# SGU gate and u projections moved onto the seven-product Winograd scheme with transposed outputs, and the spatial mixing woven between the products

A Trainium2 kernel in Tile, reviewed for correctness before it was run.

## The reference

~~~python
import math
import jax, jax.numpy as jnp
from jax import lax
import numpy as np
D_MODEL = 1024
BATCH = 1
SEQ = 512
DEPTH = 2
EXPAND = 2
BRANCH = EXPAND * D_MODEL
N_HEADS = 16
QK_HALF = 64
V_DIM = 2 * QK_HALF
QK_WIDTH = N_HEADS * 2 * QK_HALF
N_MIXERS = 2
CHUNK = 128
SGU_GROUPS = 16
SGU_GROUP_DIM = BRANCH // SGU_GROUPS
N_BUCKETS = 32
MAX_DISTANCE = 128
Q_BLOCK = 128
EPS = 1e-6
N_ATTN = (DEPTH + 1) // 2
N_SGU = DEPTH // 2
kernel_name = "hybrid_diffattn_chunked_sgu"
def rms_norm(x, g):
    xf = x.astype(jnp.float32)
    y = xf * lax.rsqrt(jnp.mean(xf * xf, axis=-1, keepdims=True) + EPS)
    return (y * g.astype(jnp.float32)).astype(x.dtype)
def t5_bucket(rel):
    n = jnp.maximum(-rel, 0)
    max_exact = N_BUCKETS // 2
    nf = jnp.maximum(n, 1).astype(jnp.float32)
    large = max_exact + (jnp.log(nf / max_exact) / math.log(MAX_DISTANCE / max_exact)
                         * (N_BUCKETS - max_exact)).astype(jnp.int32)
    large = jnp.minimum(large, N_BUCKETS - 1)
    return jnp.where(n < max_exact, n, large)
def diff_attention_branch(h, w_in, lq1, lk1, lq2, lk2, subln_g, rel_bias, lam_init):
    B, S, _ = h.shape
    proj = h @ w_in
    q = proj[..., :QK_WIDTH].reshape(B, S, N_HEADS, 2, QK_HALF)
    k = proj[..., QK_WIDTH:2 * QK_WIDTH].reshape(B, S, N_HEADS, 2, QK_HALF)
    v = proj[..., 2 * QK_WIDTH:2 * QK_WIDTH + BRANCH].reshape(B, S, N_HEADS, V_DIM)
    gate = proj[..., 2 * QK_WIDTH + BRANCH:]
    lam = (jnp.exp(jnp.sum(lq1.astype(jnp.float32) * lk1.astype(jnp.float32)))
           - jnp.exp(jnp.sum(lq2.astype(jnp.float32) * lk2.astype(jnp.float32))) + lam_init)
    q = q.transpose(3, 0, 2, 1, 4)
    k = k.transpose(3, 0, 2, 1, 4)
    v = v.transpose(0, 2, 1, 3)
    k1, k2 = k[0], k[1]
    nb = S // Q_BLOCK
    qb = q.reshape(2, B, N_HEADS, nb, Q_BLOCK, QK_HALF).transpose(3, 0, 1, 2, 4, 5)
    k_pos = jnp.arange(S, dtype=jnp.int32)
    scale = QK_HALF ** -0.5
    table = rel_bias.astype(jnp.float32)
    def block(args):
        i, q_i = args
        q_pos = i * Q_BLOCK + jnp.arange(Q_BLOCK, dtype=jnp.int32)
        rel = k_pos[None, :] - q_pos[:, None]
        bias = table[t5_bucket(rel)].transpose(2, 0, 1)
        causal = rel <= 0
        def probs(qq, kk):
            s = jnp.einsum('bhqd,bhkd->bhqk', qq, kk).astype(jnp.float32) * scale + bias
            s = jnp.where(causal, s, -jnp.inf)
            return jax.nn.softmax(s, axis=-1)
        a = probs(q_i[0], k1) - lam * probs(q_i[1], k2)
        return jnp.einsum('bhqk,bhkd->bhqd', a.astype(v.dtype), v)
    o = lax.map(block, (jnp.arange(nb, dtype=jnp.int32), qb))
    o = o.transpose(1, 0, 3, 2, 4).reshape(B, S, N_HEADS, V_DIM)
    o = rms_norm(o, subln_g) * (1.0 - lam_init)
    o = o.reshape(B, S, BRANCH)
    return o * jax.nn.silu(gate)
def spatial_gating_branch(h, w_in, v_gain, w_s, b_s):
    B, S, _ = h.shape
    proj = h @ w_in
    u = proj[..., :BRANCH]
    v = rms_norm(proj[..., BRANCH:2 * BRANCH], v_gain)
    gate = proj[..., 2 * BRANCH:]
    v = v.reshape(B, S // CHUNK, CHUNK, SGU_GROUPS, SGU_GROUP_DIM)
    causal = jnp.tril(jnp.ones((CHUNK, CHUNK), dtype=bool))
    w = jnp.where(causal[None], w_s, jnp.zeros((), w_s.dtype))
    y = jnp.einsum('gts,bcsgd->bctgd', w, v) + b_s.T[:, :, None]
    y = y.reshape(B, S, BRANCH)
    return u * y * jax.nn.silu(gate)
def setup_inputs(seed: int = 0) -> dict:
    key = jax.random.key(seed)
    ks = jax.random.split(key, 17)
    f32 = jnp.float32
    n = lambda k, shape, s: jax.random.normal(k, shape, f32) * s
    return {
        "x": n(ks[0], (BATCH, SEQ, D_MODEL), 1.0),
        "rel_bias": n(ks[1], (N_BUCKETS, N_HEADS), 0.5),
        "attn_norm": 1.0 + n(ks[2], (N_ATTN, D_MODEL), 0.02),
        "attn_w_in": n(ks[3], (N_ATTN, D_MODEL, 2 * QK_WIDTH + 2 * BRANCH), D_MODEL ** -0.5),
        "attn_lam_q1": n(ks[4], (N_ATTN, QK_HALF), 0.1),
        "attn_lam_k1": n(ks[5], (N_ATTN, QK_HALF), 0.1),
        "attn_lam_q2": n(ks[6], (N_ATTN, QK_HALF), 0.1),
        "attn_lam_k2": n(ks[7], (N_ATTN, QK_HALF), 0.1),
        "attn_subln": 1.0 + n(ks[8], (N_ATTN, V_DIM), 0.02),
        "attn_w_out": n(ks[9], (N_ATTN, BRANCH, D_MODEL), BRANCH ** -0.5),
        "sgu_norm": 1.0 + n(ks[10], (N_SGU, D_MODEL), 0.02),
        "sgu_w_in": n(ks[11], (N_SGU, D_MODEL, 3 * BRANCH), D_MODEL ** -0.5),
        "sgu_v_norm": 1.0 + n(ks[12], (N_SGU, BRANCH), 0.02),
        "sgu_w_s": n(ks[13], (N_SGU, SGU_GROUPS, CHUNK, CHUNK), CHUNK ** -0.5),
        "sgu_b_s": 1.0 + n(ks[14], (N_SGU, SGU_GROUPS, CHUNK), 0.02),
        "sgu_w_out": n(ks[15], (N_SGU, BRANCH, D_MODEL), BRANCH ** -0.5),
        "final_norm": 1.0 + n(ks[16], (D_MODEL,), 0.02),
    }
def reference(x, rel_bias, attn_norm, attn_w_in, attn_lam_q1, attn_lam_k1, attn_lam_q2,
              attn_lam_k2, attn_subln, attn_w_out, sgu_norm, sgu_w_in, sgu_v_norm, sgu_w_s,
              sgu_b_s, sgu_w_out, final_norm):
    for i in range(DEPTH):
        j = i // N_MIXERS
        if i % N_MIXERS == 0:
            lam_init = 0.8 - 0.6 * math.exp(-0.3 * i)
            h = rms_norm(x, attn_norm[j])
            y = diff_attention_branch(h, attn_w_in[j], attn_lam_q1[j], attn_lam_k1[j],
                                      attn_lam_q2[j], attn_lam_k2[j], attn_subln[j],
                                      rel_bias, lam_init)
            x = x + y @ attn_w_out[j]
        else:
            h = rms_norm(x, sgu_norm[j])
            y = spatial_gating_branch(h, sgu_w_in[j], sgu_v_norm[j], sgu_w_s[j], sgu_b_s[j])
            x = x + y @ sgu_w_out[j]
    return rms_norm(x, final_norm)
_drawn_inputs = setup_inputs
def setup_inputs(seed=0):
    import zlib
    import numpy as np
    out = dict(_drawn_inputs(seed))
    spreads = {}
    factors = {'attn_lam_k1': 3.421,
     'attn_lam_q2': 3.625,
     'attn_subln': 5.257,
     'sgu_norm': 3.438,
     'sgu_v_norm': 8.0,
     'sgu_b_s': 6.214,
     'final_norm': 2.856}
    for name, (base, spread) in spreads.items():
        noise = np.random.default_rng([zlib.crc32(name.encode()), seed]).standard_normal(out[name].shape)
        drawn = base * np.exp(spread * noise) if base else spread * noise
        out[name] = __import__('jax').numpy.asarray(drawn.astype(out[name].dtype))
    for name, factor in factors.items():
        out[name] = (out[name] * factor).astype(out[name].dtype)
    return out
~~~

## The kernel before

This version passed the check below.

~~~python
import math
from contextlib import ExitStack
import numpy as np
import concourse.bass as bass
import concourse.tile as tile
from concourse import mybir
from concourse.masks import make_identity
F32 = mybir.dt.float32
F32R = mybir.dt.float32r
I32 = mybir.dt.int32
AF = mybir.ActivationFunctionType
ALU = mybir.AluOpType
P = 128
D = 1024
S = 512
BR = 2048
NH = 16
HALF = 64
NB = S // P
KD = D // P
KB = BR // P
NBUCK = 32
MAXD = 128
EPS = 1e-6
LAM_INIT = 0.8 - 0.6 * math.exp(0.0)
NEG = -3.0e38
TLEN = 640
def bucket_onehot():
    n = (S - 1) - np.arange(TLEN)
    nn = np.maximum(n, 0)
    half = NBUCK // 2
    nf = np.maximum(nn, 1).astype(np.float32)
    large = half + (
        np.log(nf / np.float32(half)) / np.float32(math.log(MAXD / half)) * np.float32(NBUCK - half)
    ).astype(np.int32)
    large = np.minimum(large, NBUCK - 1)
    b = np.where(nn < half, nn, large)
    b = np.where(n < 0, NBUCK, b)
    oh = np.zeros((NBUCK + 1, TLEN), np.float32)
    oh[b, np.arange(TLEN)] = 1.0
    return oh
def build(ctx, tc, x, rel_bias, attn_norm, w_in, lq1, lk1, lq2, lk2, subln, w_out,
          sgu_norm, sgu_w_in, sgu_v_norm, sgu_w_s, sgu_b_s, sgu_w_out, final_norm, onehot, out):
    nc = tc.nc
    def pool(name, bufs, **kw):
        return ctx.enter_context(tc.tile_pool(name=name, bufs=bufs, **kw))
    const = pool("const", 1)
    wraw = pool("wraw", 3)
    wsp = pool("wsp", 3)
    act = pool("act", 1)
    small = pool("small", 3)
    psum = pool("psum", 8, space=bass.MemoryType.PSUM)
    dram = pool("dram", 1, space=bass.MemoryType.DRAM)
    def bank(name):
        return psum.tile([P, S], F32, tag="ps", name=name)
    def in_src(w, n0):
        return w[0, :, n0:n0 + 2 * P].rearrange("(k p) n -> p k n", p=P), [KD, 2 * P]
    def wide_src(w, c, n0):
        return w[0, c * S:(c + 1) * S, n0:n0 + S].rearrange("(k p) n -> p k n", p=P), [4, S]
    chunks = []
    def add_values(g):
        first = len(chunks)
        chunks.extend(wide_src(w_in, c, 2 * BR + g * S) for c in range(2))
        return first
    def add_pair(p):
        first = len(chunks)
        chunks.extend(in_src(w_in, base + p * 2 * P) for base in (0, BR))
        return first
    v_at, qk_at = {0: add_values(0)}, {0: add_pair(0)}
    gate_at = len(chunks)
    for c in range(NH // 2):
        chunks.append(in_src(w_in, 3 * BR + c * 2 * P))
    for p in range(1, NH // 2):
        qk_at[p] = add_pair(p)
        if p % 2 and p < NH // 2 - 1:
            v_at[p // 2 + 1] = add_values(p // 2 + 1)
    out_at = len(chunks)
    for m in range(2):
        for c in range(4):
            chunks.append(wide_src(w_out, c, m * S))
    sgu_at = len(chunks)
    for base, c in sorted(((base, c) for c in range(NH // 2) for base in (2 * BR, 0)),
                          key=lambda z: (z[1] - (z[0] > 0), z[0] == 0)):
        chunks.append(in_src(sgu_w_in, base + c * 2 * P))
    for m in range(2):
        for c in range(4):
            chunks.append(wide_src(sgu_w_out, c, m * S))
    raws, splits = {}, {}
    limit = [sgu_at]
    PIECES = 4
    def load(i):
        if i < limit[0] and i not in raws:
            src, shape = chunks[i]
            n = shape[0] // 2
            raws[i] = [wraw.tile([P, n, shape[1]], F32, tag="raw", name="raw") for _ in range(2)]
            m = n // (2 if i == 0 else 1)
            for h, raw in enumerate(raws[i]):
                for k in range(0, n, m):
                    nc.sync.dma_start(raw[:, k:k + m], src[:, h * n + k:h * n + k + m])
    def split(i, piece):
        if i >= limit[0]:
            return
        load(i)
        shape = chunks[i][1]
        if i not in splits:
            splits[i] = [wsp.tile([P] + shape, F32R, tag=t, name=t) for t in ("hi", "lo")] + [0]
        hi, lo, done = splits[i]
        if piece < done:
            return
        splits[i][2] = piece + 1
        n = shape[0] // PIECES
        sl = slice(piece * n, (piece + 1) * n)
        raw = raws[i][piece // 2][:, piece % 2 * n:(piece % 2 + 1) * n]
        nc.scalar.copy(hi[:, sl], raw)
        nc.vector.tensor_tensor(lo[:, sl], raw, hi[:, sl].bitcast(F32), ALU.subtract)
    class Chunk:
        def __init__(self, i, n):
            for p in range(PIECES):
                split(i, p)
            load(i + 1)
            load(i + 2)
            self.i, self.n, self.t = i, n, 0
            self.hi, self.lo = splits[i][0], splits[i][1]
        def tick(self):
            self.t += 1
            for p in range(PIECES):
                if self.t >= self.n * (p + 1) // (PIECES + 1):
                    split(self.i + 1, p)
    yT0 = act.tile([P, KB, S], F32, name="yT")
    xr = const.tile([P, NB, D], F32, name="xr")
    gb = yT0[:, 8:10, :].rearrange("p k n -> p (k n)")
    xv = x[0].rearrange("(b p) d -> p b d", p=P)
    grow = yT0[0:1, 0:2, :].rearrange("p k n -> p (k n)")
    nc.sync.dma_start(xr[:, 0, :], xv[:, 0, :])
    nc.scalar.dma_start(grow, attn_norm)
    load(0)
    for b in range(1, NB):
        nc.sync.dma_start(xr[:, b, :], xv[:, b, :])
    ones = const.tile([1, P], F32, name="ones")
    nc.vector.memset(ones, 1.0)
    for m in range(2):
        pg = bank("pg")
        nc.tensor.matmul(pg, lhsT=ones, rhs=grow[:, m * S:(m + 1) * S], start=True, stop=True)
        nc.scalar.copy(gb[:, m * S:(m + 1) * S], pg)
    ident = const.tile([P, P], F32, name="ident")
    make_identity(nc, ident)
    flip = const.tile([P, P], F32, name="flip")
    nc.vector.tensor_copy(flip, ident[:, ::-1])
    MAGIC = 1597463007.0 - 2.0 ** 22 - 2.0 ** 30
    def newton(dst, v, n):
        y = small.tile([P, n], F32, name=f"ry{n}")
        u = small.tile([P, n], F32, name=f"ru{n}")
        nc.vector.tensor_scalar(y.bitcast(I32), v.bitcast(I32), -0.5, MAGIC, ALU.mult, ALU.add)
        for it in range(3):
            if n == 1:
                nc.vector.scalar_tensor_tensor(u, y, v, y, ALU.mult, ALU.mult)
            else:
                nc.vector.tensor_tensor(u, y, v, ALU.mult)
                nc.vector.tensor_tensor(u, u, y, ALU.mult)
            nc.vector.scalar_tensor_tensor(dst if it == 2 else y, u, 1.5, y, ALU.add, ALU.mult)
    def rsqrt(dst, ssum, n, scale):
        v = small.tile([P, n], F32, name=f"rv{n}")
        nc.vector.tensor_scalar(v, ssum, -0.5 * scale, -0.5 * EPS, ALU.mult, ALU.add)
        newton(dst, v, n)
    hT = [act.tile([P, KD, S], F32R, name=f"hT{i}") for i in range(2)]
    yT = yT0
    junk = act.tile([P, S], F32, name="junk")
    sq = [[const.tile([P, 2], F32, name=f"sq{r}_{b}") for b in range(NB)] for r in range(3)]
    hv = [{}, {}, {}]
    def square(r, b, m=None):
        sl = slice(0, D) if m is None else slice(m * S, (m + 1) * S)
        c = 0 if m is None else m
        drop = yT[:, KB - 2:KB, :].rearrange("p k n -> p (k n)") if m is None else junk
        nc.scalar.activation(drop, xr[:, b, sl], AF.Square, accum_out=sq[r][b][:, c:c + 1])
        if c == 0:
            hv[r][b] = const.tile([P, 1], F32, name=f"hv{r}_{b}")
    def row_scale(r, b, halves):
        rs = small.tile([P, 1], F32, name="rs")
        if halves:
            nc.vector.scalar_tensor_tensor(hv[r][b], sq[r][b][:, 1:2], -0.5 / D, hv[r][b], ALU.mult, ALU.add)
        else:
            half_mean(r, b)
        newton(rs, hv[r][b], 1)
        return rs
    def half_mean(r, b):
        nc.vector.tensor_scalar(hv[r][b], sq[r][b][:, 0:1], -0.5 / D, -0.5 * EPS, ALU.mult, ALU.add)
    hi_last, hT_last, xs_last = [None], [None], [None]
    def norm_rows(r, b):
        rs = row_scale(r, b, r > 0)
        xs = yT[:, 4 + 2 * (b % 2):6 + 2 * (b % 2), :].rearrange("p k n -> p (k n)")
        for m in range(2):
            ms = slice(m * S, (m + 1) * S)
            xs_last[0] = nc.vector.scalar_tensor_tensor(xs[:, ms], xr[:, b, ms], rs, gb[:, ms], ALU.mult, ALU.mult)
        sl = slice(b * P, (b + 1) * P)
        for q in range(KD // 4):
            pt = bank("ptx")
            for j in range(4):
                k = 4 * q + j
                nc.tensor.transpose(pt[:, j * P:(j + 1) * P], xs[:, k * P:(k + 1) * P], ident)
            pq = pt.rearrange("p (j n) -> p j n", n=P)
            hi_last[0] = nc.scalar.copy(hT[0][:, 4 * q:4 * q + 4, sl], pq)
            hT_last[0] = nc.vector.tensor_tensor(hT[1][:, 4 * q:4 * q + 4, sl], pq, hT[0][:, 4 * q:4 * q + 4, sl].bitcast(F32),
                                    ALU.subtract)
    def proj_t(ps, w, c):
        cs = slice(c * P, (c + 1) * P)
        for k in range(KD):
            nc.tensor.matmul(ps, lhsT=w.hi[:, k, cs], rhs=hT[0][:, k, :], start=(k == 0), stop=False)
            nc.tensor.matmul(ps, lhsT=w.hi[:, k, cs], rhs=hT[1][:, k, :], start=False, stop=False)
            nc.tensor.matmul(ps, lhsT=w.lo[:, k, cs], rhs=hT[0][:, k, :], start=False, stop=(k == KD - 1))
            w.tick()
            yield
    def proj_n(ps, w, b, lo_last=False):
        bs = slice(b * P, (b + 1) * P)
        terms = ((0, w.hi), (0, w.lo), (1, w.hi))
        if lo_last:
            order = [(k, t) for t in (0, 2) for k in range(KD)] + [(k, 1) for k in range(KD)]
        else:
            order = [(k, t) for k in range(KD) for t in range(3)]
        n = len(order)
        for i, (k, t) in enumerate(order):
            a, m = terms[t]
            nc.tensor.matmul(ps, lhsT=hT[a][:, k, bs], rhs=m[:, k, :], start=(i == 0), stop=(i == n - 1))
            if i % 6 == 5:
                w.tick()
                yield
    def out_half(i0, m, store, cs=range(4), acc=None, finish=None):
        for c in cs:
            w = Chunk(i0 + c, 16)
            yh, yl = store(c)
            for i in range(4):
                k = 4 * c + i
                nc.scalar.copy(yh[:, i], yT[:, k, :])
                nc.vector.tensor_tensor(yl[:, i], yT[:, k, :], yh[:, i].bitcast(F32), ALU.subtract)
            for b in range(NB):
                bs = slice(b * P, (b + 1) * P)
                for j in range(4):
                    k = 4 * c + j
                    nc.tensor.matmul(acc[b], lhsT=yh[:, j, bs], rhs=w.hi[:, j, :], start=(k == 0), stop=False)
                    nc.tensor.matmul(acc[b], lhsT=yh[:, j, bs], rhs=w.lo[:, j, :], start=False, stop=False)
                    nc.tensor.matmul(acc[b], lhsT=yl[:, j, bs], rhs=w.hi[:, j, :], start=False, stop=(k == KB - 1))
                    w.tick()
                    yield
                if c == 3:
                    finish(b)
    def run(g):
        for _ in g:
            pass
    def hT_store(c):
        o = 4 * (c % 2)
        return hT[0][:, o:o + 4, :], hT[1][:, o:o + 4, :]
    class Quads:
        def __init__(self, pool, quarters):
            self.pool, self.src = pool, quarters
            self.slot = dict(zip("acdb", range(4)))
            self.next = {}
            self.tiles, self.forms, self.done = {}, {}, 0
            for name in "acdb":
                self.load(0, name)
        def tile(self, n, name, slot):
            self.next[name] = slot
            self.tiles[n, name] = self.pool.tile([P, 4, S], F32, tag=f"quarter{slot}", name="quarter")
            return self.tiles[n, name]
        def load(self, n, name, slot=None):
            if n < len(self.src):
                t = self.tile(n, name, self.slot[name] if slot is None else slot)
                for h in range(2):
                    nc.sync.dma_start(t[:, 2 * h:2 * h + 2], self.src[n](name)[:, 2 * h:2 * h + 2])
        def subtract(self, n, dst, x, y):
            for h in range(2):
                sl = slice(2 * h, 2 * h + 2)
                nc.vector.tensor_tensor(self.tiles[n, dst][:, sl], self.tiles[n, x][:, sl],
                                        self.tiles[n, y][:, sl], ALU.subtract)
                yield
        def add(self, n, dst, x):
            nc.gpsimd.dma_start(self.tiles[n, dst], self.tiles[n, x], accum_op=ALU.add)
        def split(self, n, i, name):
            hi, lo = [wsp.tile([P, 4, S], F32R, tag=t, name=t) for t in ("hi", "lo")]
            self.forms[n, i] = hi, lo
            raw = self.tiles[n, name]
            for h in range(2):
                sl = slice(2 * h, 2 * h + 2)
                nc.scalar.copy(hi[:, sl], raw[:, sl])
                nc.vector.tensor_tensor(lo[:, sl], raw[:, sl], hi[:, sl].bitcast(F32), ALU.subtract)
                yield
        def work(self, j):
            n, i = divmod(j, 7)
            if n >= len(self.src):
                return
            s, name = self.slot, "acabadc"[i]
            if i == 0 and n:
                s = self.slot = self.next
            if i == 0:
                self.next = {}
            yield from self.split(n, i, name)
            if i == 0:
                yield from self.subtract(n, "b", "b", "d")
            if i == 1:
                yield from self.subtract(n, "a", "b", "a")
                self.add(n, "c", "a")
            if i == 2:
                self.add(n, "a", "d")
            if i == 3:
                self.load(n + 1, "a", s["b"])
            if i == 4:
                self.load(n + 1, "b", s["a"])
            if i == 5:
                self.load(n + 1, "d", s["d"])
            if i == 6:
                self.load(n + 1, "c", s["c"])
    def beside(units, work):
        for _ in units:
            next(work, None)
        run(work)
    def residual(r, m, acc):
        def finish(b):
            ms = slice(m * S, (m + 1) * S)
            add = nc.vector.tensor_tensor(xr[:, b, ms], acc[b], xr[:, b, ms], ALU.add)
            square(r, b, m)
            if m == 0:
                half_mean(r, b)
            return add
        return finish
    scope = tc.tile_pool(name="att", bufs=2)
    att = scope.__enter__()
    def prepare(r, b):
        for bb in ([0, 1] if b == 0 else [b + 1]):
            if bb < NB:
                square(r, bb)
        norm_rows(r, b)
    QK, V = {}, {}
    def project_values(g, blocks, norm=None):
        i0 = v_at[g]
        if norm is not None:
            prepare(norm, 0)
            with tc.issue_after(xs_last[0].ins):
                for piece in range(PIECES):
                    split(i0, piece)
        if blocks[0] == 0:
            V[g] = att.tile([P, NB, S], F32, name="v"), [Chunk(i0, 8), None]
        v, w = V[g]
        for two in (blocks[i:i + 2] for i in range(0, len(blocks), 2)):
            ps = {b: bank("psv") for b in two}
            for half in range(2):
                if w[half] is None:
                    w[half] = Chunk(i0 + 1, 24)
                for b in two:
                    bs = slice(b * P, (b + 1) * P)
                    for j in range(4):
                        k = 4 * half + j
                        for a, m in ((0, w[half].hi), (0, w[half].lo), (1, w[half].hi)):
                            nc.tensor.matmul(ps[b], lhsT=hT[a][:, k, bs], rhs=m[:, j, :],
                                             start=(k == 0 and a == 0 and m is w[half].hi),
                                             stop=(k == KD - 1 and a == 1))
                        w[half].tick()
                        yield
                        if norm is not None and j == 1 and b + 1 < NB and half == 0:
                            prepare(norm, b + 1)
            for b in two:
                nc.scalar.copy(v[:, b, :], ps[b])
    def project_qk(p):
        qk = []
        for which in range(2):
            w = Chunk(qk_at[p] + which, 16)
            for j in range(2):
                ps = bank("psqk")
                yield from proj_t(ps, w, j)
                th = att.tile([P, NB, P], F32R, tag="qkh", name="qkh", bufs=6)
                tl = att.tile([P, NB, P], F32R, tag="qkl", name="qkl", bufs=6)
                sc = HALF ** -0.5 if which == 0 else 1.0
                pr = ps.rearrange("p (b n) -> p b n", b=NB)
                if which == 0:
                    pr = pr[:, :, ::-1]
                nc.scalar.activation(th, pr, AF.Copy, scale=sc)
                nc.vector.scalar_tensor_tensor(tl, pr, sc, th.bitcast(F32), ALU.mult, ALU.subtract)
                qk.append((th, tl))
        QK[p] = qk
    run(project_values(0, range(NB), 0))
    run(project_qk(0))
    late = ExitStack()
    for last in (hi_last[0], hT_last[0]):
        late.enter_context(tc.issue_after(last.ins))
    setup = tc.tile_pool(name="setup", bufs=1)
    stp = setup.__enter__()
    lt = yT[:, 12, 0:4 * HALF].rearrange("p (i h) -> p i h", i=4)
    for i, t in enumerate((lq1, lk1, lq2, lk2)):
        nc.scalar.dma_start(lt[:, i, :], t.broadcast_to([P, HALF]))
    lj = yT[:, 12, 4 * HALF:5 * HALF]
    ls = const.tile([P, 2], F32, name="ls")
    for i in range(2):
        nc.vector.tensor_tensor_reduce(out=lj, in0=lt[:, 2 * i, :], in1=lt[:, 2 * i + 1, :], scale=1.0,
                                       scalar=0.0, op0=ALU.mult, op1=ALU.add, accum_out=ls[:, i:i + 1])
    le = const.tile([P, 2], F32, name="le")
    neglam = const.tile([P, 1], F32, name="neglam")
    NV = KB + 1
    vecs = stp.tile([NV, P], F32, name="vecs")
    nc.scalar.dma_start(vecs[0:KB], sgu_v_norm.rearrange("o (k p) -> (o k) p", p=P))
    nc.scalar.dma_start(vecs[KB:NV], subln)
    pv = bank("pv")
    nc.tensor.transpose(pv[:, 0:NV], vecs, ident[0:NV, 0:NV])
    cols = const.tile([P, NV], F32, name="cols")
    nc.vector.tensor_copy(cols, pv[:, 0:NV])
    gv = cols[:, 0:KB]
    gsub = const.tile([P, 1], F32, name="gsub")
    nc.vector.tensor_scalar(gsub, cols[:, KB:NV], 1.0 - LAM_INIT, None, ALU.mult)
    tabx = stp.tile([NBUCK + 1, NH], F32, name="tabx")
    nc.vector.memset(tabx[NBUCK:NBUCK + 1], NEG)
    nc.scalar.dma_start(tabx[0:NBUCK], rel_bias)
    oh = yT[0:NBUCK + 1, 0:2, :].rearrange("p k n -> p (k n)")[:, 0:TLEN]
    nc.scalar.dma_start(oh, onehot)
    tb = dram.tile([NH, TLEN], F32, name="tb")
    for c in range(2):
        pt = bank("pt")
        sl = slice(c * (TLEN // 2), (c + 1) * (TLEN // 2))
        nc.tensor.matmul(pt[0:NH, 0:TLEN // 2], lhsT=tabx, rhs=oh[:, sl], start=True, stop=True)
        tbs = yT[0:NH, 10 + c, 0:TLEN // 2]
        nc.vector.tensor_copy(tbs, pt[0:NH, 0:TLEN // 2])
        nc.scalar.dma_start(tb[:, sl], tbs)
    setup.__exit__(None, None, None)
    late.close()
    for c in range(NH // 2):
        w = Chunk(gate_at + c, 16)
        for j in range(2):
            ps = bank("psg")
            run(proj_t(ps, w, j))
            nc.scalar.activation(yT[:, 2 * c + j, :], ps, AF.Silu)
    nc.scalar.activation(le, ls, AF.Exp)
    nc.vector.tensor_tensor(neglam, le[:, 1:2], le[:, 0:1], ALU.subtract)
    nc.vector.tensor_scalar(neglam, neglam, -LAM_INIT, None, ALU.add)
    class Head:
        def __init__(self, h):
            self.h = h
            qk, self.v = QK[h // 2], V[h // 4][0]
            self.q, self.k = qk[h % 2], qk[2 + h % 2]
            self.bias = self.po = None
            self.left = NB
        def need_bias(self):
            if self.bias is None:
                self.bias = att.tile([P, S], F32, name="bias")
                nc.gpsimd.dma_start(self.bias, bass.AP(tensor=tb.tensor, offset=tb.offset + self.h * TLEN,
                                                       ap=[[1, P], [1, S]]))
        def normalise(self):
            ssq = small.tile([P, NB], F32, name="ssq")
            self.on = att.tile([P, NB, P], F32, name="on", bufs=1)
            for ii in range(NB):
                nc.scalar.activation(self.on[:, ii, :], self.po[:, ii * P:(ii + 1) * P], AF.Square,
                                     accum_out=ssq[:, ii:ii + 1])
            rs = small.tile([P, NB], F32, name="rso")
            rsqrt(rs, ssq, NB, 1.0 / P)
            nc.vector.tensor_tensor(self.on, self.po.rearrange("p (b n) -> p b n", b=NB),
                                    rs.unsqueeze(2).broadcast_to([P, NB, P]), ALU.mult)
        def close(self):
            pt = bank("pto")
            for i in range(NB):
                nc.tensor.transpose(pt[:, i * P:(i + 1) * P], self.on[:, i, :], flip)
            nc.vector.scalar_tensor_tensor(yT[:, self.h, :], pt, gsub, yT[:, self.h, :], ALU.mult, ALU.mult)
    class Group:
        def __init__(self, *parts):
            self.parts, col = [], 0
            for hd, i in parts:
                n = (i + 1) * P
                self.parts.append((hd, i, slice(col, col + n)))
                col += n
            self.width = col
        def scores(self):
            m = len(self.parts)
            ps = [bank("pss") for _ in range(2)]
            for hd, i, cs in self.parts:
                hd.need_bias()
                for t, (a, c) in enumerate(((0, 0), (0, 1), (1, 0))):
                    for f in range(2):
                        fs = slice(f * HALF, (f + 1) * HALF)
                        nc.tensor.matmul(ps[f][:, cs], lhsT=hd.q[a][fs, i],
                                         rhs=hd.k[c][fs, 0:i + 1].rearrange("p b n -> p (b n)"),
                                         start=(t == 0), stop=(t == 2))
            self.e = e = [att.tile([P, S], F32, name=f"e{f}", bufs=3 - f) for f in range(2)]
            nm = small.tile([P, 4], F32, name="nm")
            l = small.tile([P, 4], F32, name="l")
            for j, (hd, i, cs) in enumerate(self.parts):
                n = (i + 1) * P
                for f in range(2):
                    col = slice(2 * j + f, 2 * j + f + 1)
                    nc.vector.tensor_tensor_reduce(out=e[f][:, cs], in0=ps[f][:, cs], in1=hd.bias[:, S - n:S],
                                                   scale=-1.0, scalar=-NEG, op0=ALU.add, op1=ALU.min,
                                                   accum_out=nm[:, col])
                    nc.scalar.activation(e[f][:, cs], e[f][:, cs], AF.Exp, scale=-1.0, bias=nm[:, col],
                                         accum_out=l[:, col])
            r = small.tile([P, 4], F32, name="r")
            r2 = small.tile([P, 2], F32, name="r2")
            nc.vector.reciprocal(r[:, 0:2 * m], l[:, 0:2 * m])
            nc.vector.tensor_scalar(r2[:, 0:m], r[:, 1:2 * m:2], neglam, None, ALU.mult)
            for j, (hd, i, cs) in enumerate(self.parts):
                nc.vector.tensor_scalar(e[0][:, cs], e[0][:, cs], r[:, 2 * j:2 * j + 1], None, ALU.mult)
                nc.vector.scalar_tensor_tensor(e[0][:, cs], e[1][:, cs], r2[:, j:j + 1], e[0][:, cs],
                                               ALU.mult, ALU.add)
        def flip(self):
            pa = bank("pa")
            for c in range(0, self.width, P):
                nc.tensor.transpose(pa[:, c:c + P], self.e[0][:, c:c + P], ident)
            self.at = att.tile([P, S], F32, name="at", bufs=2)
            nc.scalar.copy(self.at[:, 0:self.width], pa[:, 0:self.width])
        def values(self):
            for hd, i, cs in self.parts:
                if hd.po is None:
                    hd.po = bank("po")
                j = hd.h % NB
                for b in range(i + 1):
                    c = cs.start + b * P
                    nc.tensor.matmul(hd.po[:, i * P:(i + 1) * P], lhsT=self.at[:, c:c + P],
                                     rhs=hd.v[:, b, j * P:(j + 1) * P], start=(b == 0), stop=(b == i))
                hd.left -= 1
                if hd.left == 0:
                    hd.normalise()
    def attention_steps(heads):
        one, two = heads
        groups = [Group((one, 3)), Group((one, 2), (one, 0)), Group((one, 1), (two, 1)), Group((two, 3)),
                  Group((two, 2), (two, 0))]
        slots = [[] for _ in range(len(groups) + 5)]
        for t, g in enumerate(groups):
            slots[t].append((2, g.scores))
            slots[t + 2].append((0, g.flip))
            slots[t + 3].append((1, g.values))
        slots[6].append((3, one.close))
        slots[9].append((3, two.close))
        return [[f for _, f in sorted(sl, key=lambda z: z[0])] for sl in slots]
    def interleave(slots, filler, units, drain=True):
        n = len(slots)
        done = 0
        for t, sl in enumerate(slots):
            for f in sl:
                f()
            want = units * (t + 1) // n
            while done < want:
                if next(filler, StopIteration) is StopIteration:
                    break
                done += 1
        if drain:
            run(filler)
    i0 = out_at
    acc = {}
    def last_units():
        yield from project_qk(NH // 2 - 1)
        for b in range(NB):
            acc[b] = bank(f"acc{b}")
        yield from out_half(i0, 0, hT_store, range(3), acc)
    def units(p):
        if p % 2:
            yield from project_qk(p)
            yield from project_values(p // 2 + 1, range(2))
        else:
            yield from project_values(p // 2, range(2, NB))
            yield from project_qk(p)
    rest = last_units()
    for p in range(1, NH // 2 + 1):
        steps = attention_steps([Head(2 * p - 2), Head(2 * p - 1)])
        if p < NH // 2 - 1:
            interleave(steps, units(p), 48)
        else:
            interleave(steps, rest, 40, p == NH // 2)
    scope.__exit__(None, None, None)
    quarters = tc.tile_pool(name="quarters", bufs=1)
    qp = quarters.__enter__()
    def sgu_quarter(n):
        def of(name):
            r, c = divmod("abcd".index(name), 2)
            return wide_src(sgu_w_in, r, BR + n * D + c * S)[0]
        return of
    run(out_half(i0, 0, hT_store, [3], acc, residual(1, 0, acc)))
    yps = tc.tile_pool(name="yp", bufs=2)
    yp = yps.__enter__()
    def yp_store(c):
        return [yp.tile([P, 4, S], F32R, tag=t, name=t) for t in ("yh", "yl")]
    acc = [bank(f"acc{b}") for b in range(NB)]
    quads = Quads(qp, [sgu_quarter(n) for n in range(BR // D)])
    gen = out_half(i0 + 4, 1, lambda c: (hT_store if c < 2 else yp_store)(c), range(4), acc,
                   residual(1, 1, acc))
    H = S // 2
    first = yT[:, 12:16, :].rearrange("p k n -> p (k n)").rearrange("p (k n) -> p k n", n=H)
    gb = yT[:, 6:8, :].rearrange("p k n -> p (k n)")
    last_mm = []
    turned = [[bank("ptx") for _ in range(2)]]
    def rows(b):
        rs = row_scale(1, b, True)
        x0 = 8 + 2 * (b % 2)
        xs = yT[:, x0:x0 + 2, :].rearrange("p k n -> p (k n)")
        for m in range(2):
            ms = slice(m * S, (m + 1) * S)
            xs_last[0] = nc.vector.scalar_tensor_tensor(xs[:, ms], xr[:, b, ms], rs, gb[:, ms], ALU.mult, ALU.mult)
        sl = slice(b * P, (b + 1) * P)
        hs = slice(b % 2 * P, (b % 2 + 1) * P)
        pq = []
        for q in range(2):
            pt = turned[b % 2][q]
            with tc.issue_after(last_mm[0].ins) if last_mm else ExitStack():
                for j in range(4):
                    k = 4 * q + j
                    nc.tensor.transpose(pt[:, j * P:(j + 1) * P], xs[:, k * P:(k + 1) * P], ident)
            pq.append(pt.rearrange("p (j n) -> p j n", n=P))
            if b < 2:
                qs = slice(4 * q, 4 * q + 4)
                nc.scalar.copy(hT[0][:, qs, sl], pq[q])
                nc.vector.tensor_tensor(hT[1][:, qs, sl], pq[q], hT[0][:, qs, sl].bitcast(F32), ALU.subtract)
                nc.scalar.copy(first[:, qs, hs], pq[q])
        return b, pq
    def part(hi, lo, raw):
        nc.scalar.copy(hi, raw)
        nc.vector.tensor_tensor(lo, raw, hi.bitcast(F32), ALU.subtract)
    for c in range(4):
        ahead = quads.work(c - 2) if c > 1 else iter(())
        for u in range(16):
            next(gen)
            next(ahead, None)
            if (c, u) == (3, 13):
                rows(0)
        run(ahead)
        if c == 2:
            nc.scalar.dma_start(gb, sgu_norm.broadcast_to([P, D]))
    run(gen)
    yps.__exit__(None, None, None)
    scope = tc.tile_pool(name="sums", bufs=1)
    sp = scope.__enter__()
    sums = {n: [sp.tile([P, 4, H], F32R, name=f"{n}{t}") for t in ("h", "l")] for n in ("s1", "s2", "s3", "s4")}
    def raw_sums(b, pq):
        hs = slice(b % 2 * P, (b % 2 + 1) * P)
        x0 = 8 + 2 * (b % 2)
        raw = dict(zip(("s3", "s1", "s2", "s4"),
                       (yT[:, r, :].rearrange("p (j n) -> p j n", n=P) for r in (x0, x0 + 1, 4 + b % 2, 6 + b % 2))))
        f = first[:, :, hs]
        put = {n: (sums[n][0][:, :, hs], sums[n][1][:, :, hs], raw[n]) for n in raw}
        nc.scalar.copy(raw["s1"], pq[1])
        nc.vector.tensor_tensor(raw["s1"], pq[0], raw["s1"], ALU.add)
        nc.vector.tensor_tensor(raw["s2"], f[:, 0:4], raw["s1"], ALU.subtract)
        part(*put["s2"])
        yield
        nc.vector.tensor_tensor(raw["s3"], pq[0], f[:, 0:4], ALU.subtract)
        part(*put["s3"])
        yield
        part(*put["s1"])
        yield
        nc.vector.tensor_tensor(raw["s4"], f[:, 4:8], raw["s2"], ALU.add)
        part(*put["s4"])
        yield
        sl = slice(b * P, (b + 1) * P)
        for q in (1, 0):
            qs = slice(4 * q, 4 * q + 4)
            part(hT[0][:, qs, sl], hT[1][:, qs, sl], pq[q])
        yield
    def of_h(q, half):
        return [h[:, 4 * q:4 * q + 4, half * H:(half + 1) * H] for h in hT]
    sides = [of_h(0, 0), of_h(1, 0), sums["s2"], sums["s3"], sums["s1"], sums["s4"], of_h(1, 1)]
    def product_n(ps, a, w, start):
        more = {} if start else {"skip_group_check": True}
        for i in range(2):
            rs = slice(i * P, (i + 1) * P)
            for k in range(4):
                nc.tensor.matmul(ps[i], lhsT=a[0][:, k, rs], rhs=w[0][:, k, :], start=(start and k == 0), stop=False, **more)
                nc.tensor.matmul(ps[i], lhsT=a[0][:, k, rs], rhs=w[1][:, k, :], start=False, stop=False, **more)
                last_mm[:] = [nc.tensor.matmul(ps[i], lhsT=a[1][:, k, rs], rhs=w[0][:, k, :], start=False,
                                               stop=(k == 3), **more)]
                yield
    vss = const.tile([P, NB, BR // S], F32, name="vss")
    def value(n, c, half, i):
        g, b = 8 * n + 4 * c, 2 * half + i
        return yT[:, g:g + 4, b * P:(b + 1) * P], vss[:, b, 2 * n + c:2 * n + c + 1]
    def of_bank(ps):
        return ps.rearrange("p (g c) -> p g c", c=P)
    def keep(n, c, half, ps):
        for i in range(2):
            nc.scalar.copy(value(n, c, half, i)[0], of_bank(ps[i]))
    def total(v, acc):
        nc.scalar.activation(junk.rearrange("p (g c) -> p g c", c=P), v, AF.Square, accum_out=acc)
    def plus(n, c, half, ps):
        for i in range(2):
            v, acc = value(n, c, half, i)
            nc.vector.tensor_tensor(v, of_bank(ps[i]), v, ALU.add)
            total(v, acc)
    i0 += 8
    assert i0 == sgu_at
    late = []
    for n in range(BR // D):
        for i in range(7):
            if i == 0:
                px, py = [[bank(t) for _ in range(2)] for t in ("px", "py")]
                if n == 0:
                    turned.append([bank("ptx") for _ in range(2)])
            ps = py if i in (1, 3, 6) else px
            a, w = sides[i], quads.forms[n, i]
            work = quads.work(7 * n + i + 2)
            if n == BR // D - 1 and i == 5:
                limit[0] = len(chunks)
                load(i0)
            if n == BR // D - 1 and i > 4:
                work = (split(i0, 2 * (i - 5) + h) for h in range(2))
            units = product_n(ps, a, w, i in (0, 1, 3))
            if n == 0 and i < 2:
                for u, _ in enumerate(units):
                    if (u, i) == (3, 0):
                        rows(1)
                    if (u, i) in ((7, 0), (1, 1)):
                        late.append(raw_sums(*rows(2 + i)))
                if i == 1:
                    for g in late:
                        next(g)
                    with tc.issue_after(xs_last[0].ins):
                        for j in (2, 3):
                            run(quads.work(j))
            else:
                beside(units, work)
            if n == 0 and 0 < i < 5:
                for g in late:
                    next(g)
            if i == 0:
                keep(n, 0, 0, px)
            if i == 1:
                plus(n, 0, 0, py)
            if i == 2:
                keep(n, 0, 1, px)
            if i == 4:
                keep(n, 1, 1, px)
                plus(n, 1, 1, py)
            if i == 5:
                keep(n, 1, 0, px)
                for h in range(2):
                    total(*value(n, 1, 0, h))
            if i == 6:
                plus(n, 0, 1, py)
    scope.__exit__(None, None, None)
    quarters.__exit__(None, None, None)
    vs = small.tile([P, NB], F32, name="vs")
    vrs = const.tile([P, NB], F32, name="vrs")
    nc.vector.tensor_reduce(vs, vss, mybir.AxisListType.X, ALU.add)
    rsqrt(vrs, vs, NB, 1.0 / BR)
    for b in range(NB):
        sl = slice(b * P, (b + 1) * P)
        nc.vector.tensor_scalar(yT[:, :, sl], yT[:, :, sl], vrs[:, b:b + 1], None, ALU.mult)
    scope = tc.tile_pool(name="sgu", bufs=1)
    sp = scope.__enter__()
    wsn = sp.tile([P, KB, P], F32, name="wsn")
    nc.gpsimd.dma_start(wsn, sgu_w_s[0].rearrange("g t s -> t g s"))
    nc.gpsimd.affine_select(wsn, wsn, pattern=[[0, KB], [-1, P]], compare_op=ALU.is_ge, fill=0.0, base=0,
                            channel_multiplier=1)
    bs_bc = sp.tile([P, KB * P], F32, name="bs_bc")
    nc.gpsimd.dma_start(bs_bc, sgu_b_s.rearrange("o g t -> o (g t)").broadcast_to([P, KB * P]))
    wst = sp.tile([P, KB, P], F32, name="wst")
    sg = {}
    def gate(c):
        w = Chunk(i0 + (0 if c == 0 else 2 * c - 1), 16)
        for j in range(2):
            ps = bank("psgt")
            run(proj_t(ps, w, j))
            sg[2 * c + j] = sp.tile([P, S], F32, name="sg", bufs=5)
            nc.scalar.activation(sg[2 * c + j], ps, AF.Silu)
    gate(0)
    gate(1)
    for q in range(KB // 4):
        pt = bank("ptw")
        for j in range(4):
            nc.tensor.transpose(pt[:, j * P:(j + 1) * P], wsn[:, 4 * q + j, :], ident)
        nc.vector.tensor_copy(wst[:, 4 * q:4 * q + 4, :], pt.rearrange("p (g t) -> p g t", t=P))
    for c in range(KB // 2):
        w = Chunk(i0 + (2 * c + 2 if c < KB // 2 - 1 else 2 * c + 1), 16)
        for j in range(2):
            g = 2 * c + j
            py = bank("psy")
            for b in range(NB):
                nc.tensor.matmul(py[:, b * P:(b + 1) * P], lhsT=yT[:, g, b * P:(b + 1) * P], rhs=wst[:, g, :],
                                 start=True, stop=True)
            bb = bs_bc[:, g * P:(g + 1) * P].unsqueeze(1).broadcast_to([P, NB, P])
            yg = yT[:, g, :]
            nc.vector.scalar_tensor_tensor(yg.rearrange("p (b t) -> p b t", b=NB),
                                           py.rearrange("p (b t) -> p b t", b=NB), gv[:, g:g + 1], bb,
                                           ALU.mult, ALU.add)
            nc.vector.tensor_tensor(yg, yg, sg[g], ALU.mult)
            ps = bank("psu")
            run(proj_t(ps, w, j))
            nc.vector.tensor_tensor(yg, ps, yg, ALU.mult)
        if c + 2 < KB // 2:
            gate(c + 2)
    i0 += 16
    scope.__exit__(None, None, None)
    yps = tc.tile_pool(name="yp2", bufs=2)
    yp = yps.__enter__()
    fin = yp.tile([P, D], F32, name="fin", bufs=1)
    nc.scalar.dma_start(fin, final_norm.rearrange("(o d) -> o d", o=1).broadcast_to([P, D]))
    acc = [bank(f"acc{b}") for b in range(NB)]
    run(out_half(i0, 0, hT_store, range(4), acc, residual(2, 0, acc)))
    for b in range(NB):
        nc.vector.tensor_tensor(xr[:, b, 0:S], xr[:, b, 0:S], fin[:, 0:S], ALU.mult)
    ov = out[0].rearrange("(b p) d -> p b d", p=P)
    acc = [bank(f"acc{b}") for b in range(NB)]
    last = residual(2, 1, acc)
    def emit(b):
        rs = row_scale(2, b, True)
        nc.scalar.activation(xr[:, b, 0:S], xr[:, b, 0:S], AF.Copy, scale=rs)
        nc.vector.scalar_tensor_tensor(xr[:, b, S:D], xr[:, b, S:D], rs, fin[:, S:D], ALU.mult, ALU.mult)
        for m in range(2):
            nc.sync.dma_start(ov[:, b, m * S:(m + 1) * S], xr[:, b, m * S:(m + 1) * S])
    def finish(b):
        add = last(b)
        if b < NB - 2:
            emit(b)
        elif b == NB - 1:
            emit(b - 1)
            with tc.issue_after(add.ins):
                emit(b)
    run(out_half(i0 + 4, 1, hT_store, range(4), acc, finish))
    yps.__exit__(None, None, None)
_INS = ["x", "rel_bias", "attn_norm", "attn_w_in", "attn_lam_q1", "attn_lam_k1", "attn_lam_q2", "attn_lam_k2",
        "attn_subln", "attn_w_out", "sgu_norm", "sgu_w_in", "sgu_v_norm", "sgu_w_s", "sgu_b_s", "sgu_w_out",
        "final_norm"]
def kernel(**inputs):
    import concourse.bacc as bacc
    from concourse.bass_utils import run_bass_kernel_spmd
    nc = bacc.Bacc("TRN2", target_bir_lowering=False, num_devices=1, dynamic_dma_scratch_size=4096)
    arrays, args = {}, []
    named = [(n, np.ascontiguousarray(inputs[n])) for n in _INS] + [("onehot", bucket_onehot())]
    for name, a in named:
        arrays[f"in_{name}"] = a
        args.append(nc.dram_tensor(f"in_{name}", a.shape, mybir.dt.from_np(a.dtype), kind="ExternalInput").ap())
    args.append(nc.dram_tensor("out_y", (1, S, D), F32, kind="ExternalOutput").ap())
    with tile.TileContext(nc) as tc, ExitStack() as ctx:
        build(ctx, tc, *args)
    r = run_bass_kernel_spmd(nc, [arrays], core_ids=[0])
    return r.results[0]["out_y"]
~~~

## The change

The value projection already multiplies h by `sgu_w_in` with seven half-size products instead of eight. This version sends the gate and u columns through the same quarter loader and the same activation sums, with the weights stationary so that results come out with features on partitions. The spatial mixing, bias and multiplications happen in place in `yT` between products. To make room, `s3` takes over the unused quarter of `hT`, the bias is loaded in halves, and held partial results borrow the `raw` weight slots.

~~~diff
--- before.py
+++ after.py
@@ -78,11 +78,8 @@
     for m in range(2):
         for c in range(4):
             chunks.append(wide_src(w_out, c, m * S))
     sgu_at = len(chunks)
-    for base, c in sorted(((base, c) for c in range(NH // 2) for base in (2 * BR, 0)),
-                          key=lambda z: (z[1] - (z[0] > 0), z[0] == 0)):
-        chunks.append(in_src(sgu_w_in, base + c * 2 * P))
     for m in range(2):
         for c in range(4):
             chunks.append(wide_src(sgu_w_out, c, m * S))
     raws, splits = {}, {}
@@ -558,20 +555,21 @@
             interleave(steps, rest, 40, p == NH // 2)
     scope.__exit__(None, None, None)
     quarters = tc.tile_pool(name="quarters", bufs=1)
     qp = quarters.__enter__()
+    columns = [BR, BR + D, 2 * BR, 0, 2 * BR + D, D]
     def sgu_quarter(n):
         def of(name):
             r, c = divmod("abcd".index(name), 2)
-            return wide_src(sgu_w_in, r, BR + n * D + c * S)[0]
+            return wide_src(sgu_w_in, r, columns[n] + c * S)[0]
         return of
     run(out_half(i0, 0, hT_store, [3], acc, residual(1, 0, acc)))
     yps = tc.tile_pool(name="yp", bufs=2)
     yp = yps.__enter__()
     def yp_store(c):
         return [yp.tile([P, 4, S], F32R, tag=t, name=t) for t in ("yh", "yl")]
     acc = [bank(f"acc{b}") for b in range(NB)]
-    quads = Quads(qp, [sgu_quarter(n) for n in range(BR // D)])
+    quads = Quads(qp, [sgu_quarter(n) for n in range(len(columns))])
     gen = out_half(i0 + 4, 1, lambda c: (hT_store if c < 2 else yp_store)(c), range(4), acc,
                    residual(1, 1, acc))
     H = S // 2
     first = yT[:, 12:16, :].rearrange("p k n -> p (k n)").rearrange("p (k n) -> p k n", n=H)
@@ -600,8 +598,10 @@
                 nc.scalar.copy(hT[0][:, qs, sl], pq[q])
                 nc.vector.tensor_tensor(hT[1][:, qs, sl], pq[q], hT[0][:, qs, sl].bitcast(F32), ALU.subtract)
                 nc.scalar.copy(first[:, qs, hs], pq[q])
         return b, pq
+    def of_h(q, half):
+        return [h[:, 4 * q:4 * q + 4, half * H:(half + 1) * H] for h in hT]
     def part(hi, lo, raw):
         nc.scalar.copy(hi, raw)
         nc.vector.tensor_tensor(lo, raw, hi.bitcast(F32), ALU.subtract)
     for c in range(4):
@@ -617,9 +617,15 @@
     run(gen)
     yps.__exit__(None, None, None)
     scope = tc.tile_pool(name="sums", bufs=1)
     sp = scope.__enter__()
-    sums = {n: [sp.tile([P, 4, H], F32R, name=f"{n}{t}") for t in ("h", "l")] for n in ("s1", "s2", "s3", "s4")}
+    sums = {n: [sp.tile([P, 4, H], F32R, name=f"{n}{t}") for t in ("h", "l")] for n in ("s1", "s2", "s4")}
+    sums["s3"] = of_h(0, 1)
+    wst = sp.tile([P, KB, P], F32, name="wst")
+    bs_bc = sp.tile([P, KB // 2 * P], F32, name="bs_bc")
+    def spread_bias(m):
+        src = sgu_b_s.rearrange("o g t -> o (g t)")[:, m * KB // 2 * P:(m + 1) * KB // 2 * P]
+        nc.gpsimd.dma_start(bs_bc, src.broadcast_to([P, KB // 2 * P]))
     def raw_sums(b, pq):
         hs = slice(b % 2 * P, (b % 2 + 1) * P)
         x0 = 8 + 2 * (b % 2)
         raw = dict(zip(("s3", "s1", "s2", "s4"),
@@ -639,14 +645,10 @@
         nc.vector.tensor_tensor(raw["s4"], f[:, 4:8], raw["s2"], ALU.add)
         part(*put["s4"])
         yield
         sl = slice(b * P, (b + 1) * P)
-        for q in (1, 0):
-            qs = slice(4 * q, 4 * q + 4)
-            part(hT[0][:, qs, sl], hT[1][:, qs, sl], pq[q])
+        part(hT[0][:, 4:8, sl], hT[1][:, 4:8, sl], pq[1])
         yield
-    def of_h(q, half):
-        return [h[:, 4 * q:4 * q + 4, half * H:(half + 1) * H] for h in hT]
     sides = [of_h(0, 0), of_h(1, 0), sums["s2"], sums["s3"], sums["s1"], sums["s4"], of_h(1, 1)]
     def product_n(ps, a, w, start):
         more = {} if start else {"skip_group_check": True}
         for i in range(2):
@@ -684,13 +686,8 @@
                     turned.append([bank("ptx") for _ in range(2)])
             ps = py if i in (1, 3, 6) else px
             a, w = sides[i], quads.forms[n, i]
             work = quads.work(7 * n + i + 2)
-            if n == BR // D - 1 and i == 5:
-                limit[0] = len(chunks)
-                load(i0)
-            if n == BR // D - 1 and i > 4:
-                work = (split(i0, 2 * (i - 5) + h) for h in range(2))
             units = product_n(ps, a, w, i in (0, 1, 3))
             if n == 0 and i < 2:
                 for u, _ in enumerate(units):
                     if (u, i) == (3, 0):
@@ -722,62 +719,104 @@
                 for h in range(2):
                     total(*value(n, 1, 0, h))
             if i == 6:
                 plus(n, 0, 1, py)
-    scope.__exit__(None, None, None)
-    quarters.__exit__(None, None, None)
+            if n == 0 and i == 4:
+                nc.gpsimd.dma_start(wst, sgu_w_s[0].rearrange("g t s -> t g s"))
+                spread_bias(0)
+                nc.gpsimd.affine_select(wst, wst, pattern=[[0, KB], [-1, P]], compare_op=ALU.is_ge, fill=0.0, base=0,
+                                        channel_multiplier=1)
+            if n == 1 and 1 <= i < 5:
+                q = i - 1
+                pt = bank("ptw")
+                for j in range(4):
+                    nc.tensor.transpose(pt[:, j * P:(j + 1) * P], wst[:, 4 * q + j, :], ident)
+                nc.vector.tensor_copy(wst[:, 4 * q:4 * q + 4, :], pt.rearrange("p (g t) -> p g t", t=P))
     vs = small.tile([P, NB], F32, name="vs")
     vrs = const.tile([P, NB], F32, name="vrs")
     nc.vector.tensor_reduce(vs, vss, mybir.AxisListType.X, ALU.add)
     rsqrt(vrs, vs, NB, 1.0 / BR)
     for b in range(NB):
         sl = slice(b * P, (b + 1) * P)
         nc.vector.tensor_scalar(yT[:, :, sl], yT[:, :, sl], vrs[:, b:b + 1], None, ALU.mult)
-    scope = tc.tile_pool(name="sgu", bufs=1)
-    sp = scope.__enter__()
-    wsn = sp.tile([P, KB, P], F32, name="wsn")
-    nc.gpsimd.dma_start(wsn, sgu_w_s[0].rearrange("g t s -> t g s"))
-    nc.gpsimd.affine_select(wsn, wsn, pattern=[[0, KB], [-1, P]], compare_op=ALU.is_ge, fill=0.0, base=0,
-                            channel_multiplier=1)
-    bs_bc = sp.tile([P, KB * P], F32, name="bs_bc")
-    nc.gpsimd.dma_start(bs_bc, sgu_b_s.rearrange("o g t -> o (g t)").broadcast_to([P, KB * P]))
-    wst = sp.tile([P, KB, P], F32, name="wst")
-    sg = {}
-    def gate(c):
-        w = Chunk(i0 + (0 if c == 0 else 2 * c - 1), 16)
-        for j in range(2):
-            ps = bank("psgt")
-            run(proj_t(ps, w, j))
-            sg[2 * c + j] = sp.tile([P, S], F32, name="sg", bufs=5)
-            nc.scalar.activation(sg[2 * c + j], ps, AF.Silu)
-    gate(0)
-    gate(1)
-    for q in range(KB // 4):
-        pt = bank("ptw")
-        for j in range(4):
-            nc.tensor.transpose(pt[:, j * P:(j + 1) * P], wsn[:, 4 * q + j, :], ident)
-        nc.vector.tensor_copy(wst[:, 4 * q:4 * q + 4, :], pt.rearrange("p (g t) -> p g t", t=P))
-    for c in range(KB // 2):
-        w = Chunk(i0 + (2 * c + 2 if c < KB // 2 - 1 else 2 * c + 1), 16)
-        for j in range(2):
-            g = 2 * c + j
-            py = bank("psy")
-            for b in range(NB):
-                nc.tensor.matmul(py[:, b * P:(b + 1) * P], lhsT=yT[:, g, b * P:(b + 1) * P], rhs=wst[:, g, :],
-                                 start=True, stop=True)
-            bb = bs_bc[:, g * P:(g + 1) * P].unsqueeze(1).broadcast_to([P, NB, P])
-            yg = yT[:, g, :]
-            nc.vector.scalar_tensor_tensor(yg.rearrange("p (b t) -> p b t", b=NB),
-                                           py.rearrange("p (b t) -> p b t", b=NB), gv[:, g:g + 1], bb,
-                                           ALU.mult, ALU.add)
-            nc.vector.tensor_tensor(yg, yg, sg[g], ALU.mult)
-            ps = bank("psu")
-            run(proj_t(ps, w, j))
-            nc.vector.tensor_tensor(yg, ps, yg, ALU.mult)
-        if c + 2 < KB // 2:
-            gate(c + 2)
-    i0 += 16
+    def product_t(ps, a, w, start):
+        for f in range(4):
+            for k in range(4):
+                for t, (x, y) in enumerate(((0, 0), (0, 1), (1, 0))):
+                    clear = start and f % 2 == 0 and k == 0 and t == 0
+                    nc.tensor.matmul(ps[f // 2][:, f % 2 * H:(f % 2 + 1) * H], lhsT=w[x][:, k, f * P:(f + 1) * P],
+                                     rhs=a[y][:, k, :], start=clear, stop=(k == 3 and t == 2),
+                                     skip_group_check=not (start and f % 2 == 0))
+                yield
+    px, py = [[bank(t) for _ in range(2)] for t in ("px", "py")]
+    psy = [bank("psy") for _ in range(4)]
+    def mix(g):
+        ps, yg = psy[g % 4], yT[:, g, :].rearrange("p (b t) -> p b t", b=NB)
+        for b in range(NB):
+            nc.tensor.matmul(ps[:, b * P:(b + 1) * P], lhsT=yT[:, g, b * P:(b + 1) * P], rhs=wst[:, g, :],
+                             start=True, stop=True)
+        bb = bs_bc[:, g % 8 * P:(g % 8 + 1) * P].unsqueeze(1).broadcast_to([P, NB, P])
+        nc.vector.scalar_tensor_tensor(yg, ps.rearrange("p (b t) -> p b t", b=NB), gv[:, g:g + 1], bb,
+                                       ALU.mult, ALU.add)
+    def temp():
+        return wraw.tile([P, 2, S], F32, tag="raw", name="raw")
+    def hold(t, ps):
+        for f in range(2):
+            nc.scalar.copy(t[:, f], ps[f])
+    def times(gates, m, c, half, ps, t=None, add=True):
+        for f in range(2):
+            g = 8 * m + 4 * c + 2 * f
+            v = ps[f]
+            if add:
+                nc.vector.tensor_tensor(t[:, f], ps[f], t[:, f], ALU.add)
+                v = t[:, f]
+            if gates:
+                nc.scalar.activation(t[:, f], v, AF.Silu)
+                v = t[:, f]
+            y = yT[:, g:g + 2, half * H:(half + 1) * H]
+            nc.vector.tensor_tensor(y, v.rearrange("p (j n) -> p j n", n=H), y, ALU.mult)
+    VB = BR // D
+    for m in range(2):
+        for gates in (True, False):
+            n = VB + 2 * m + (not gates)
+            final = m == 1 and not gates
+            t1 = temp()
+            if final:
+                t4, t2 = temp(), temp()
+            for i in range(7):
+                work = quads.work(7 * n + i + 2)
+                if final and i == 5:
+                    limit[0] = len(chunks)
+                    load(i0)
+                if final and i > 4:
+                    work = (split(i0, 2 * (i - 5) + h) for h in range(2))
+                beside(product_t(py if i in (1, 3, 6) else px, sides[i], quads.forms[n, i], i in (0, 1, 3)), work)
+                if m == 0 and gates and i in (2, 3):
+                    for g in range(4 * i - 8, 4 * i - 4):
+                        mix(g)
+                    if i == 3:
+                        spread_bias(1)
+                if m == 0 and not gates and i > 2:
+                    mix(5 + i)
+                if m == 1 and gates and i < 4:
+                    mix(12 + i)
+                if i == 0:
+                    hold(t1, px)
+                if i == (2 if m == 0 and gates else 1):
+                    times(gates, m, 0, 0, py, t1)
+                if i == 2:
+                    t2 = t2 if final else temp()
+                    hold(t2, px)
+                if i == 4:
+                    t4 = t4 if final else temp()
+                    hold(t4, px)
+                    times(gates, m, 1, 1, py, t4)
+                if i == 5:
+                    times(gates, m, 1, 0, px, temp() if gates else None, False)
+                if i == 6:
+                    times(gates, m, 0, 1, py, t2)
     scope.__exit__(None, None, None)
+    quarters.__exit__(None, None, None)
     yps = tc.tile_pool(name="yp2", bufs=2)
     yp = yps.__enter__()
     fin = yp.tile([P, D], F32, name="fin", bufs=1)
     nc.scalar.dma_start(fin, final_norm.rearrange("(o d) -> o d", o=1).broadcast_to([P, D]))
~~~

## The check

The check is the build for the chip, then a run in the instruction-level simulator with its race detector on. The run must end, and the outputs must be finite and agree with the reference within bounds. The ways it can end:

A. it passes
B. a data race: two accesses to the same memory (SBUF, PSUM or DRAM) that nothing orders, a PSUM bank conflict among them
C. a semaphore race: a wait that different increments can meet, or an increment or clear that is not ordered with a wait and can change what the wait sees
D. deadlock or hang: instructions wait on each other for ever, whether the build finds the cycle, the simulator stops, or the run times out
E. NaN or inf turns up in an output or on the way
F. wrong values: finite, but they differ from the reference by more than the check allows
G. a read of memory that was never written or still holds another tile's data, or an access out of bounds
H. the build refuses the kernel: no space, an operand or instruction that the hardware rules do not allow, or a check of the builder such as low-precision accumulation
I. the chip stops the program with an error

## The review, before the run

**Algebra.** The forms per trip are W11, W21, −T2, −T3, T1, W22 and −T4. The sides are A11, A12, −S2, −S3, S1, S4 and A22.
- `px` goes P1, U2, U4, U4+P3. `py` goes P2, then P7, then P7−P4.
- `t1`+`py` at i=1 or 2 is C11. `t4`+`py` at i=4 is C22. `px` at i=5 is C12. `t2`+`py` at i=6 is C21.
- The `(c, half)` arguments of the four `times` calls match these.
- `columns` gives gate 4096 and 5120 for n=2 and 4, and u 0 and 1024 for n=3 and 5. This agrees with `n = VB + 2 * m + (not gates)`.

**PSUM written bits.** This is the most delicate new idea. `clear = start and f % 2 == 0 and k == 0 and t == 0` starts each bank once, and the odd f half begins without a start.
- The Trainium skill's page "PSUM — Partial Sum Buffer" says a starting matmul clears the bits of the whole 2 KiB bank, so columns 256..511 are overwritten on their first write.
- The odd half cannot overtake the start. Both halves need the same operand pieces and the same prior readers of the whole bank, and accesses to one bank are serialised.
- Later products with `start` false find every bit set.
- The group check is skipped exactly where no start occurs.

**Banks.** `px` and `py` take 4 and `psy` takes 4, which is all 8. Nothing else calls `bank` until `acc`, after their last readers. In the n=1 value trip, 4 banks plus one `ptw` at a time fit.

**`s3` inside `hT`.** `sums["s3"] = of_h(0, 1)` replaces A21, which is no side of any product. `proj_t`, which would read A21, is no longer called for the SGU. The last step of `raw_sums` now writes only chunks 4:8. Five `next` calls still meet five yields.

**Mixing order.** Mixes 0–3 come at i=2 and 4–7 at i=3 of the first gate pass. Mixes 8–11 come in the first u pass and 12–15 in the second gate pass.
- Each comes before the `times` on its rows. The first gate pass delays C11 to i=2, still before `py` restarts at i=3.
- `spread_bias(1)` follows mix 7, and `g % 8` indexes the right half.
- `wst` is transposed in place in four quads during n=1, i=1..4, before any mix.

**`raw` slots (3).** In an ordinary pass `t1` dies by i=2, `t2` lives from i=2 to 6, and `t4` and the i=5 temp are brief. At most two or three are live.
- In the final pass `load(i0)` at i=5 needs two slots. `t1` was freed at i=1 and `t4` at i=4, while `t2` keeps the third.
- No product waits on these loads, so no cycle forms.

**`hi`/`lo` slots (3).** Forms j, j+1 and j+2 are live, as before. Forms (2,0) and (2,1) are made at n=1, i=5 and 6, now that the `split` override there is gone. In the final pass `quads.work` would return nothing at j=42 and 43, so replacing it loses nothing.

**Quarter slots.** `next` becomes `slot` at each new n and holds all four names by (n,6). The rotation continues correctly through n=5.

**Chunk indices.** `sgu_at` now points at `sgu_w_out`, and `i0 += 16` is removed to match.

**SBUF, the place deserving least trust.** `sums` is 24 KiB of sums, 8 of `wst` and 4 of `bs_bc`, so 36 KiB. The earlier peak had 32 KiB there.
- Fixed pools are about 146 KiB: `act` 66, `wsp` 48, `wraw` 12, `const` and `small` about 20. `quarters` adds 32, for a total near 214 KiB.
- Of 224 KiB, `dynamic_dma_scratch_size=4096` should leave about 220. It fits unless tiny tiles are padded far more than 32 bytes.

**Numerics.** The three-term hi/lo split and these sums already carried the values. Reusing them for u and gate adds error of the same small order.

**Engines and dtypes.** Each `tensor_tensor` has at most one PSUM input, GpSimd touches only SBUF, and every F32R operand is written by a copy or subtract into an F32R tile.

Chances: A 82%, B 2%, C 1%, D 4%, E 1%, F 4%, G 1%, H 4%, I 1%.

Forecast: A

## The result

The version passed the check. It also gave the right result on a Trainium2 chip.

## Which parts matter

Each of these was run through the same check:

- the change without its part at lines 82 to 84 (from `for base, c in sorted(((base, c) for c in range(NH // 2) for base in (`) of the kernel before: was refused by the build ("AssertionError: matmul output free dimension mismatch: expected 256 (rhs free dimension), but got 512 /   line 863, in kernel: build(ctx, tc, *args) /   line 827, in build: run(out_half(i0, 0, hT_store, range(4), acc, residual(2, 0, acc)))")

## Why

The version passed the check and gave the right result on the chip. One run with a part left out decides the chunk-index question. The other explanations below come from reading the code against that pass.

**Chunk hand-off.** `chunks` now holds `sgu_w_out` from index `sgu_at` on. The old `in_src(sgu_w_in, ...)` entries are gone, and so is `i0 += 16`.
- With the `in_src` entries left in, `i0` still equals `sgu_at`, so `out_half` takes a chunk of shape `[8, 256]` instead of `[4, 512]`.
- The build refused it: "matmul output free dimension mismatch: expected 256 (rhs free dimension), but got 512", at `run(out_half(i0, 0, hT_store, range(4), acc, residual(2, 0, acc)))`. The two deletions belong together.

**Two halves in one PSUM bank.** Bank `ps[f // 2]` carries f even in columns 0–255 and f odd in 256–511. `clear = start and f % 2 == 0 and k == 0 and t == 0` starts each bank once in each product whose `start` is true.
- The Trainium skill, page "PSUM — Partial Sum Buffer", says a starting matmul clears the written bits of the whole 2 KiB bank. The odd half's first write therefore overwrites, and later ones add.
- Suppose the odd half also started. The even half's data would survive that product, but its bits would be clear. The next product into the bank without a start (i=2 for `px`, i=6 for `py`) would then overwrite the held sum instead of adding to it. The result would be wrong values. Not run.

**`s3` inside `hT`.** `sums["s3"] = of_h(0, 1)` uses chunks 0–3 of tokens 256–511, which no entry of `sides` reads as plain h. The last step of `raw_sums` now writes only `hT[0][:, 4:8, sl]` and its low part. Keeping the old loop `for q in (1, 0)` would have overwritten S3 after it was formed. Not run.

**Mixing in place in `yT`.** Rows must be mixed before a gate multiplies them.
- In the first gate pass, groups 0–3 are mixed at i=2 and 4–7 at i=3. `times` reaches groups 0–3 at i=2, after the mixes in code order, and groups 4–7 at i=4.
- That is why the condition reads `i == (2 if m == 0 and gates else 1)`. At i=1 it would gate unmixed values. Not run.
- P2, the part of C11 that `py` holds, is still whole at i=2, because `py` restarts at i=3.
- Groups 8–11 are mixed in the first u pass and 12–15 in the second gate pass at i=0..3, before their `times`.

**Bias halves.** `spread_bias(1)` comes after `mix(7)` in code order, and mixes 8–15 index with `g % 8`. Tile orders the reload behind the earlier readers of `bs_bc`.

**Spatial weights.** `wst` is transposed over itself one quad at a time at n=1, i=1..4. Each copy overwrites only the quad whose four transposes it reads. Every mix comes later.

**Slots.**
- In the final pass, `load(i0)` at i=5 needs two of the three `raw` slots. `t1` was last read at i=1 and `t4` at i=4, and only `t2` lives on to i=6.
- `px`, `py` and `psy` take all eight banks.
- The SBUF estimate of about 214 KiB fits under about 220 KiB, and the build accepted it.

**Not settled.** The runs do not show the exact SBUF total, nor whether taking `t4` and `t2` early in the final pass is needed. They do not show the size of the error against the bounds either.

## On a chip

A simulator pass alone leaves open whether the real written bits behave as modelled when two column halves share one start; the skill's PSUM page says a mistake there gives wrong numbers and no error. Here the reported chip run gave the right result, so that point is closed for these inputs. Nothing shown covers other inputs or the speed.

## The review in hindsight

The review was right. Its most delicate step was on the PSUM bits: "a starting matmul clears the bits of the whole 2 KiB bank, so columns 256..511 are overwritten on their first write." It was backed by checking which trips pass `start` and by matching each `(c, half)` to its product.

The mixing order was counted group by group. It noted that C11 waits until i=2, "still before `py` restarts at i=3". The `raw` slots of the final pass were counted at the point where `load(i0)` enters.

One place was brief. The chunk hand-off got one line, "`i0 += 16` is removed to match", although it is the place where the run with a part left out fails. The line is correct, but comparing the shapes `[8, 256]` and `[4, 512]` would have shown what a mismatch does.

It named SBUF space as least trusted. The build accepted the allocation, so that doubt did not come true; the exact total is not shown.

## What to carry to other kernels

When two accumulation regions open at once take disjoint columns of one PSUM bank on the same partitions, start the bank once per round of accumulation, on the first matmul issued there. Check that no matmul of the other region can be issued before that start, that the previous round has been read, and every later product that adds without a start: a second start within the round keeps the other region's data but turns its next add into an overwrite. Disjoint partitions within one 32-partition quadrant are not enough to keep two regions apart. When entries are removed from a list that is addressed by running offsets, check every offset step after it and the shape of the entry each consumer then gets; here leaving the entries in made the build refuse a matmul. For work done in place between other products, write out for each row group the trip of the producer and the trip of the first consumer.
